# A change to a kernel

A Trainium2 kernel in raw Bass. Each change is traced through the code before it is run; then its result is given, and at the end why.

## The inputs

From the reference program:

~~~python
D_MODEL = 1024
BATCH = 1
SEQ = 256
DEPTH = 2
MEM_LEN = 256
EPS = 1e-6
N_A = DEPTH // 2
N_B = DEPTH - N_A
SSM_EXPAND = 2
D_INNER = SSM_EXPAND * D_MODEL
SSM_HEADDIM = 64
SSM_HEADS = D_INNER // SSM_HEADDIM
SSM_GROUPS = 4
SSM_HPG = SSM_HEADS // SSM_GROUPS
D_STATE = 128
D_CONV = 4
SSD_CHUNK = 256
CONV_DIM = D_INNER + 2 * SSM_GROUPS * D_STATE
IN_PROJ_DIM = D_INNER + CONV_DIM + SSM_HEADS
ATT_HEADS = 16
ATT_HEADDIM = D_MODEL // ATT_HEADS
MOBA_BLOCK = 256
MOBA_TOPK = 3
Q_CHUNK = 64
REL_BUCKETS = 32
REL_MAX_DIST = 128
MEM_HEADS = 4
MEM_HEADDIM = D_MODEL // MEM_HEADS
D_FF = -(-8 * D_MODEL // (3 * 256)) * 256
SEQ_ALIGN = 256
kernel_name = 'yoco_ssd_moba_hybrid'
_drawn_inputs = setup_inputs
def setup_inputs(seed: int = 0) -> dict:
    key = jax.random.key(seed)
    ks = jax.random.split(key, 32)
    f32 = jnp.float32
    D = D_MODEL
    def nrm(k, shape, fan_in):
        return jax.random.normal(k, shape, f32) * (fan_in ** -0.5)
    def gain(k, shape):
        return 1.0 + 0.05 * jax.random.normal(k, shape, f32)
    dt0 = jnp.exp(jax.random.uniform(ks[7], (N_A, SSM_HEADS), f32)
                  * (math.log(0.1) - math.log(0.001)) + math.log(0.001))
    dt0 = jnp.maximum(dt0, 1e-4)
    return {
        'x': jax.random.normal(ks[0], (BATCH, SEQ, D), f32),
        'mem': jax.random.normal(ks[1], (BATCH, MEM_LEN, D), f32),
        'mix_pre_g': gain(ks[2], (DEPTH, D)),
        'mix_post_g': gain(ks[3], (DEPTH, D)),
        'ssm_w_in': nrm(ks[4], (N_A, D, IN_PROJ_DIM), D),
        'ssm_conv_w': nrm(ks[5], (N_A, D_CONV, CONV_DIM), D_CONV),
        'ssm_conv_b': 0.01 * jax.random.normal(ks[6], (N_A, CONV_DIM), f32),
        'ssm_dt_bias': dt0 + jnp.log(-jnp.expm1(-dt0)),
        'ssm_a_log': jnp.log(jax.random.uniform(ks[8], (N_A, SSM_HEADS), f32, 1.0, 16.0)),
        'ssm_d': gain(ks[9], (N_A, SSM_HEADS)),
        'ssm_norm_g': gain(ks[10], (N_A, D_INNER)),
        'ssm_w_out': nrm(ks[11], (N_A, D_INNER, D), D_INNER),
        'kv_norm_g': gain(ks[12], (D,)),
        'w_kv': nrm(ks[13], (D, 2 * D), D),
        'moba_w_q': nrm(ks[14], (N_B, D, D), D),
        'moba_w_o': nrm(ks[15], (N_B, D, D), D),
        'rel_bias': 0.5 * jax.random.normal(ks[16], (REL_BUCKETS, ATT_HEADS), f32),
        'mem_norm_g': gain(ks[17], (D,)),
        'mem_pre_g': gain(ks[18], (DEPTH, D)),
        'mem_post_g': gain(ks[19], (DEPTH, D)),
        'mem_w_q': nrm(ks[20], (DEPTH, D, D), D),
        'mem_w_kv': nrm(ks[21], (DEPTH, D, 2 * D), D),
        'mem_w_o': nrm(ks[22], (DEPTH, D, D), D),
        'ffn_pre_g': gain(ks[23], (DEPTH, D)),
        'ffn_post_g': gain(ks[24], (DEPTH, D)),
        'ffn_w_gu': nrm(ks[25], (DEPTH, D, 2 * D_FF), D),
        'ffn_w_down': nrm(ks[26], (DEPTH, D_FF, D), D_FF),
    }
def setup_inputs(seed=0):
    import zlib
    import numpy as np
    out = dict(_drawn_inputs(seed))
    spreads = {}
    factors = {'ssm_conv_b': 4.614}
    for name, (base, spread) in spreads.items():
        noise = np.random.default_rng([zlib.crc32(name.encode()), seed]).standard_normal(out[name].shape)
        drawn = base * np.exp(spread * noise) if base else spread * noise
        out[name] = jnp.asarray(drawn.astype(out[name].dtype))
    for name, factor in factors.items():
        out[name] = (out[name] * factor).astype(out[name].dtype)
    return out
~~~

## The kernel

This version passes the check below. Parts that the changes do not touch are left out, as marked.

~~~python
import math
from contextlib import ExitStack
import concourse.bass as bass
from concourse import mybir
F32, F32R, BF16 = mybir.dt.float32, mybir.dt.float32r, mybir.dt.bfloat16
ALU = mybir.AluOpType
ACT = mybir.ActivationFunctionType
AX = mybir.AxisListType
P = 128
D = 1024
S = 256
ST = S // P
KD = D // P
EPS = 1e-6
DI = 2 * D
STEPS = 32
SSM_HEADS, SSM_GROUPS, NSTATE, HD = 32, 4, 128, 64
XT = DI // P
CONV = DI + 2 * SSM_GROUPS * NSTATE
CT = CONV // P
GT = XT // SSM_GROUPS
TAPS = 4
DFF = 2816
FT = DFF // P
AH = 16
# ... lines 26 to 31 stand in the diff
NEG = -1e30
BIG = 3e38
G_ROW, D_ROW, COL_ROW = 32, 64, 96
CAUS = P + S
C_ID, C_TRI, C_STEP, C_HOT, C_END = 0, P, P + S, 2 * P + S, 2 * P + 2 * S
MOBA_UNITS = [(name, i) for i in range(D // TC) for name in ("mk", "mv")]
KIND = {"xbc": "T", "z": "T", "w_out": "M", "k0": "T", "v0": "V", "q0": "T", "wo0": "M", "gu0": "T", "down0": "M",
        "mq": "T", "mk": "T", "mv": "V", "mo": "M", "k1": "T", "v1": "V", "q1": "T", "wo1": "M", "gu1": "T", "down1": "M"}
PIECES = [
    ("xbc", 0, CONV // TC), ("z", 0, DI // TC), ("k0", 0, D // TC), ("v0", 0, 2), ("w_out", 0, XT // MR), ("v0", 2, 2),
    ("q0", 0, D // TC), ("wo0", 0, KD // MR), ("k1", 0, 2), ("gu0", 0, 2 * DFF // TC), ("down0", 0, FT // MR), ("k1", 2, 2),
    ("mq", 0, D // TC), ("v1", 0, 1), *[(name, i, 1) for name, i in MOBA_UNITS], ("v1", 1, 1), ("mo", 0, KD // MR), ("v1", 2, 2),
    ("q1", 0, D // TC), ("wo1", 0, KD // MR), ("gu1", 0, 2 * DFF // TC), ("down1", 0, FT // MR),
]
HEAD = 4
LAG = 2
WARM = [5, 2, 2]
BLAG = 1
CB_STEP = 2
SSD_FILL_UNITS = [("k0", 0), ("k0", 1), ("k0", 2), ("k0", 3), ("v0", 0), ("v0", 1)]
SSD_PIECES = [(name, i, half, part) for name, i in SSD_FILL_UNITS for half in range(2) for part in range(3)]
def fill_step(n):
    return n // 2
U = {}
NAME_OF = []
for _name, _first, _count in PIECES:
    for _i in range(_first, _first + _count):
        U[(_name, _i)] = len(NAME_OF)
        NAME_OF.append((_name, _i))
NUNITS = len(NAME_OF)
Y_TAKEN = {p + LAG: (p,) for p in range(XT - 2)}
Y_TAKEN[XT] = (XT - 2, XT - 1)
Y_REST = {8: 0, 12: 1, 18: 2, 20: 3}
CAUSAL_AT = {1: 1, 5: 2, 9: 3}
SSD_SPLITS, SSD_COPIES = {}, {}
for _n, (_name, _i) in enumerate(SSD_FILL_UNITS):
    _step = fill_step(6 * _n)
    SSD_SPLITS[_step], SSD_SPLITS[_step + 1] = (U[(_name, _i)] + 2, 0), (U[(_name, _i)] + 2, 1)
    SSD_COPIES[fill_step(6 * _n + 5)] = (_name, _i)
def freed_by(name, i):
# ... lines 72 to 77 left out
V_OF = {n: v for v, n in enumerate(BANKED)}
# ... lines 79 to 89 left out
def program(nc, A, out):
# ... lines 91 to 94 left out
    def unit_source(name, i):
# ... lines 96 to 101 left out
        if name in ("v0", "v1"):
            return row_tiles(A["mem_w_kv"][int(name[1])], 0, KD, D + i * TC, TC)
# ... lines 104 to 111 left out
        if name == "mv":
            return row_tiles(A["w_kv"], 0, KD, D + i * TC, TC)
        w = {"w_out": A["ssm_w_out"][0], "wo0": A["mem_w_o"][0], "wo1": A["mem_w_o"][1], "mo": A["moba_w_o"][0],
             "down0": A["ffn_w_down"][0], "down1": A["ffn_w_down"][1]}[name]
        return row_tiles(w, i * MR, MR, 0, D)
    with ExitStack() as ctx:
# ... lines 118 to 124 left out
        def sem(name):
            return ctx.enter_context(nc.semaphore(name))
# ... lines 127 to 130 left out
        x = place("x", [P, ST, D], F32)
# ... lines 132 to 137 left out
        memV = place("memV", [P, ST, D], F32)
        post_row = place("post_row", [P, D], F32)
        pre_row = place("pre_row", [P, D], F32)
        ntmp = place("ntmp", [P, ST, D], F32)
        pick = place("pick", [P, SSM_HEADS, P], BF16, at[0] - ST * D * 4)
# ... lines 143 to 145 left out
        stats = place("stats", [P, 6, 32], F32)
# ... lines 147 to 176 left out
        mV = place("mV", [P, ST, D], F32, phase + 40960)
# ... lines 178 to 187 left out
        first_row, _ = shared("first_row", [P, D], F32, 0)
# ... lines 189 to 216 left out
        act_step = sem("act_step")
        dve_step = sem("dve_step")
        x_loaded, mem_loaded = [sem(f"x_loaded{t}") for t in range(ST)], sem("mem_loaded")
        par_loaded, const_loaded, rows_loaded = sem("par_loaded"), sem("const_loaded"), sem("rows_loaded")
        ident_loaded, dtw_loaded = sem("ident_loaded"), sem("dtw_loaded")
        first_hi, first_lo, pre_first, zeros_made = sem("first_hi"), sem("first_lo"), sem("pre_first"), sem("zeros_made")
        row_loaded = sem("row_loaded")
        cols_loaded, cols_made = sem("cols_loaded"), sem("cols_made")
        pre_loaded, post_loaded = sem("pre_loaded"), sem("post_loaded")
        consts_made = sem("consts_made")
        eps_made = sem("eps_made")
        sum_ready = sem("sum_ready")
        stat_ready = sem("stat_ready")
        x_ready = sem("x_ready")
        u_ready = sem("u_ready")
        turned = sem("turned")
        turn_hi, turn_lo = sem("turn_hi"), sem("turn_lo")
        par_cleared = sem("par_cleared")
        par_turned = sem("par_turned")
        dtw_hi_done, dtw_lo_done = sem("dtw_hi_done"), sem("dtw_lo_done")
        dt_mm, dt_copied, dt_turned = sem("dt_mm"), sem("dt_copied"), sem("dt_turned")
        dt_biased, dt_logged = sem("dt_biased"), sem("dt_logged")
        dt_ready, cum_mm, cum_hi, cum_ready = sem("dt_ready"), sem("cum_mm"), sem("cum_hi"), sem("cum_ready")
        dt_ln = sem("dt_ln")
        brow_mm, brow_ready, brow_stored = sem("brow_mm"), sem("brow_ready"), sem("brow_stored")
        conv_first, conv_silu = sem("conv_first"), sem("conv_silu")
        cb_mm, cb_ready, cb_causal, pick_made, sel_made = sem("cb_mm"), sem("cb_ready"), sem("cb_causal"), sem("pick_made"), sem("sel_made")
        xtok_mm, xtok_ready = sem("xtok_mm"), sem("xtok_ready")
        row_mm, decay_ready, mt_ready = sem("row_mm"), sem("decay_ready"), sem("mt_ready")
        y_mm, y_ready, ysq_ready, ssq_mm, rs_ready = sem("y_mm"), sem("y_ready"), sem("ysq_ready"), sem("ssq_mm"), sem("rs_ready")
        ysum_added = sem("ysum_added")
        yn_ready, y_hi_done, y_lo_done = sem("yn_ready"), sem("y_hi_done"), sem("y_lo_done")
        a_mm, a_neg, a_exp, a_norm = sem("a_mm"), sem("a_neg"), sem("a_exp"), sem("a_norm")
        a_turned, a_probT, a_out, a_hi, a_lo = sem("a_turned"), sem("a_probT"), sem("a_out"), sem("a_hi"), sem("a_lo")
        b_mm, b_read, b_neg, b_exp, b_norm = sem("b_mm"), sem("b_read"), sem("b_neg"), sem("b_exp"), sem("b_norm")
        b_turned, b_probT, b_out, b_hi, b_lo = sem("b_turned"), sem("b_probT"), sem("b_out"), sem("b_hi"), sem("b_lo")
        bias_loaded = sem("bias_loaded")
        h_hi, h_lo = sem("h_hi"), sem("h_lo")
        head_mm, head_gate, head_up = sem("head_mm"), sem("head_gate"), sem("head_up")
# ... lines 256 to 261 stand in the diff
            def mark(self, ins):
                ins.then_inc(self.sem, 1)
                self.n += 1
            def wait(self, i=0, per=0):
                self.eng.wait_ge(self.sem, self.n + i * per if per else self.n)
        TURN_GAIN = [A["mix_pre_g"][0], A["mem_norm_g"], A["mem_pre_g"][0], A["ffn_pre_g"][0],
                     A["mix_pre_g"][1], A["kv_norm_g"], A["mem_pre_g"][1], A["ffn_pre_g"][1]]
        POST_GAIN = [A["mix_post_g"][0], A["mem_post_g"][0], A["ffn_post_g"][0],
                     A["mix_post_g"][1], A["mem_post_g"][1], A["ffn_post_g"][1]]
        POST_TURN = [2, 3, 4, 6, 7, None]
        M_OF_POST = ["w_out", "wo0", "down0", "mo", "wo1", "down1"]
        def stat_col(n, t, after):
            return 4 + 4 * n + (2 * t + after if POST_TURN[n] is not None else t)
        def sums_in(c, half):
            return c + 1 if c < 4 else 2 * (c - 4) + 5 + half
        def last_unit(name):
            return max(u for (n, _), u in U.items() if n == name)
        def units_ahead(n):
            last = last_unit(M_OF_POST[n])
            return last + (2 if last + 1 < NUNITS and NAME_OF[last + 1][0] == "gu1" else 3)
        def norms_made(k):
            return 4 * (k - (k > 5))
        def added(k):
            return (GT - 1) * (k // GT) + k % GT
        def every_row(row):
            return bass.AP(row.tensor, row.offset, [[0, P]] + [list(d) for d in row.ap])
        block = ctx.enter_context(nc.Block())
        @block.sync
        def _(sp):
            def load(u):
                name, i = NAME_OF[u]
                if u >= SLOTS:
                    sp.wait_ge(w_used, u - SLOTS + 1)
                src = unit_source(name, i)
                dst = raw[:, u % SLOTS, :].rearrange("p (k n) -> p k n", n=src.shape[-1])
                sp.dma_start(dst, src).then_inc(w_loaded[u % SLOTS], 16)
            for t in range(ST):
                sp.dma_start(x[:, t, :], A["x"][0, t * P:(t + 1) * P, :]).then_inc(x_loaded[t], 16)
            sp.dma_start(const[:, 0:P], A["consts"][:, 0:P]).then_inc(ident_loaded, 16)
            load(0)
            sp.wait_ge(par_cleared, 1)
            sp.dma_start(par_rows[0:TAPS * CT, 0, :], A["ssm_conv_w"][0].rearrange("k (c p) -> (k c) p", p=P)).then_inc(par_loaded, 16)
            sp.dma_start(par_rows[0:CT, 1, :], A["ssm_conv_b"][0].rearrange("(c p) -> c p", p=P)).then_inc(par_loaded, 16)
            sp.dma_start(par_rows[G_ROW:G_ROW + XT, 1, :], A["ssm_norm_g"][0].rearrange("(c p) -> c p", p=P)).then_inc(par_loaded, 16)
            sp.dma_start(d_pair[D_ROW:D_ROW + XT, :], A["ssm_d"][0].rearrange("(c e) -> c e", e=2)).then_inc(par_loaded, 16)
            load(1)
            sp.dma_start(const[:, P:C_HOT], A["consts"][:, P:C_HOT]).then_inc(const_loaded, 16)
            sp.dma_start(dtw[:], row_tiles(w_in, 0, KD, DI + CONV, SSM_HEADS)).then_inc(dtw_loaded, 16)
            for u in range(2, SLOTS):
                load(u)
            for u in range(SLOTS, NUNITS):
                load(u)
# ... lines 314 to 322 stand in the diff
            pool.wait_ge(par_cleared, 1)
            for m in range(2):
                cols = slice(COL_ROW + m * KD, COL_ROW + m * KD + KD)
                pool.dma_start(par_rows[cols, 1, :], TURN_GAIN[4 + m].rearrange("(k p) -> k p", p=P)).then_inc(cols_loaded, 16)
            pool.wait_ge(u_ready, 1)
            pool.dma_start(dt_row[:, 0, :], every_row(A["ssm_dt_bias"][0])).then_inc(rows_loaded, 16)
            pool.dma_start(dt_row[:, 1, :], every_row(A["ssm_a_log"][0])).then_inc(rows_loaded, 16)
            pool.dma_start(relb[:], A["rel_bias"]).then_inc(rows_loaded, 16)
            pool.dma_start(hot[:], A["consts"][0:BUCKETS, C_HOT:C_END]).then_inc(rows_loaded, 16)
            pool.wait_ge(par_loaded, 64)
            pool.wait_ge(cols_loaded, 32)
            d_rows = slice(D_ROW, D_ROW + XT)
            pool.tensor_copy(par_rows[d_rows, 1, :].rearrange("c (e n) -> c e n", e=2), d_pair[d_rows, :].unsqueeze(2).broadcast_to([XT, 2, HD])).then_inc(consts_made, 1)
            pool.wait_ge(u_ready, 4)
            pool.wait_ge(w_used, 3)
            pool.dma_start(pre_row[:], every_row(TURN_GAIN[1])).then_inc(pre_loaded, 16)
            pool.dma_start(memV[:], mem_t).then_inc(mem_loaded, 16)
            pool.dma_start(post_row[:], every_row(POST_GAIN[0])).then_inc(post_loaded, 16)
            pool.wait_ge(brow_ready, 1)
            pool.dma_start(bias_rows, brows[:]).then_inc(brow_stored, 16)
            triangle = const[:, C_TRI:C_TRI + P].unsqueeze(1).broadcast_to([P, 2, P])
            def causal(g):
                pool.wait_ge(cb_ready, g + 1)
                pool.wait_ge(cb_causal, g)
                diagonal = cbT[:, g % 2, :].rearrange("p (b n) -> p b n", n=P)[:, 0:3:2, :]
                pool.tensor_tensor(diagonal, diagonal, triangle, ALU.mult).then_inc(cb_causal, 1)
            for n in range(6):
                turn = POST_TURN[n]
                if turn not in (None, 4):
                    pool.wait_ge(u_ready, norms_made(turn))
                    pool.dma_start(pre_row[:], every_row(TURN_GAIN[turn])).then_inc(pre_loaded, 16)
                if n == 0:
                    for k in range(XT):
                        if k in CAUSAL_AT:
                            causal(CAUSAL_AT[k])
                        total = ysum[:, k // GT % 2, :]
                        if k % GT:
                            if k % GT > 1:
                                pool.wait_ge(ysum_added, added(k - 1))
                            pool.wait_ge(ysq_ready, k + 1)
                            pool.tensor_tensor(total, total, ysq[:, k % 2, :], ALU.add).then_inc(ysum_added, 1)
# ... lines 364 to 369 stand in the diff
                        pool.wait_ge(w_used, last_unit("down0") + 1 + pair)
                        heads = slice(2 * pair, 2 * pair + 2)
                        for c0, c, base in ((0, S, 0), (S, P, P)):
                            src = bass.AP(bias_rows.tensor, base + pair * 6 * P, [[1, P], [3 * P, 2], [1, c]])
                            pool.dma_start(mbias[:, heads, c0:c0 + c], src).then_inc(bias_loaded, 16)
        @block.tensor
        def _(pe):
            ident = const[:, C_ID:C_ID + P]
            tri_ones = const[:, C_TRI:C_TRI + S]
            def product(dst, passes, first, last):
                for n, (a, b) in enumerate(passes):
                    ins = pe.matmul(dst, a, b, start=first and n == 0, stop=last and n == len(passes) - 1,
                                    skip_group_check=True)
                return ins
            def t_unit(u, b, act_hi, act_lo, halves=range(2), i=0, per=0, turn=None):
                slot = u % SLOTS
                pe.wait_ge(w_hi_done, i * per + (u + 1) if per else u + 1)
                if turn:
                    pe.wait_ge(turn_hi, 4 * turn + 4)
                for c in halves:
                    for k in range(KD):
                        cols = slice(k * TC + c * P, k * TC + (c + 1) * P)
                        pe.matmul(bank[:, b, c * S:(c + 1) * S], hi[:, slot, cols], act_hi[:, k, :],
                                  start=c == halves[0] and k == 0, stop=False, skip_group_check=True)
                if turn:
                    turn_done(turn)
                for c in halves:
                    for k in range(KD):
                        cols = slice(k * TC + c * P, k * TC + (c + 1) * P)
                        pe.matmul(bank[:, b, c * S:(c + 1) * S], hi[:, slot, cols], act_lo[:, k, :],
                                  start=False, stop=False, skip_group_check=True)
                pe.wait_ge(w_lo_done, i * per + (u + 1) if per else u + 1)
                for c in halves:
                    for k in range(KD):
                        cols = slice(k * TC + c * P, k * TC + (c + 1) * P)
                        ins = pe.matmul(bank[:, b, c * S:(c + 1) * S], lo[:, slot, cols], act_hi[:, k, :],
                                        start=False, stop=k == KD - 1, skip_group_check=True)
                return ins
            def first_unit():
                for k in range(KD):
# ... lines 410 to 455 left out
            def v_products(slot, b, act, w, halves, first=False, last=False, rows=range(KD)):
                for t in halves:
                    for k in rows:
                        cols = slice(k * TC, (k + 1) * TC)
                        ins = pe.matmul(bank[:, b, t * TC:(t + 1) * TC], act[:, k, t * P:(t + 1) * P], w[:, slot, cols],
                                        start=first and t == halves[0] and k == 0, stop=last and k == KD - 1, skip_group_check=True)
                return ins
            def v_unit(u, b, act_hi, act_lo, halves=range(2)):
# ... lines 464 to 467 left out
                return v_products(u % SLOTS, b, act_hi, lo, halves, last=True)
# ... lines 469 to 492 left out
            def fill_piece(n):
# ... lines 494 to 504 left out
                if KIND[name] == "T":
                    ins = t_products(slot, b, act, w, half, first=part == 0, last=part == 2)
                else:
                    ins = v_products(slot, b, act, w, [half], first=part == 0, last=part == 2)
                if half and part == 2:
                    ins.then_inc(w_used, 1)
            def t_products(slot, b, act, w, c, first=False, last=False):
                for k in range(KD):
                    cols = slice(k * TC + c * P, k * TC + (c + 1) * P)
                    ins = pe.matmul(bank[:, b, c * S:(c + 1) * S], w[:, slot, cols], act[:, k, :],
                                    start=first and k == 0, stop=last and k == KD - 1, skip_group_check=True)
# ... lines 516 to 528 left out
            def m_part(name, act_hi, act_lo, ready, last_y=None):
                n = last_unit(name) - U[(name, 0)] + 1
                def part(i, t, half, r):
                    u, k = U[(name, i)], i * MR + r
                    ah, al = act_hi[:, k, t * P:(t + 1) * P], act_lo[:, k, t * P:(t + 1) * P]
                    cols = slice(r * D + half * 512, r * D + half * 512 + 512)
# ... lines 535 to 558 left out
            def turn(k, name=None, i=0, tokens=range(ST)):
                for t in tokens:
# ... lines 561 to 564 left out
                    for half in range(2):
                        pe.wait_ge(u_ready, norms_made(k) + 2 * t + half + 1)
                        for q in range(4):
                            c = (half * 4 + q) * P
                            ins = pe.transpose(bank[:, 4 + 2 * t + half, q * P:(q + 1) * P], ntmp[:, t, c:c + P], ident)
# ... lines 570 to 572 left out
            def wo1_products(i, tokens, halves, rows=range(MR)):
                u = U[("wo1", i)]
                for t in tokens:
                    for r in rows:
                        k = i * MR + r
                        ah, al = actT_hi[:, k, t * P:(t + 1) * P], actT_lo[:, k, t * P:(t + 1) * P]
                        for half in halves:
                            cols = slice(r * D + half * 512, r * D + half * 512 + 512)
# ... lines 581 to 785 left out
            def staggered_feed_forward():
                u0 = U[("gu1", 0)]
                first_rows, other_rows = range(KD // 2), range(KD // 2, KD)
                def first_tokens(i, last=True):
# ... lines 790 to 798 left out
                    if i == 0:
                        first_tokens_low(0)
                        pe.wait_ge(turn_lo, 4 * 7 + 2)
                        v_products(slot, b, actT_lo, hi, [0], last=True).then_inc(head_mm, 1)
                    else:
                        v_products(slot, b, actT_lo, hi, [0])
                def first_tokens_low(i):
                    pe.wait_ge(w_lo_done, u0 + i + 1)
                    return v_products((u0 + i) % SLOTS, (2, 3, 0, 1)[i], actT_hi, lo, [0], last=i > 0)
                def second_tokens(i):
# ... lines 809 to 820 left out
                    v_products(slot, b, actT_lo, hi, [1], last=True).then_inc(w_used, 1)
# ... lines 822 to 862 left out
            for s in range(pairs + BLAG + 1):
# ... lines 864 to 880 left out
                if BLAG <= s < pairs + BLAG:
# ... lines 882 to 885 left out
                    for a in range(2):
                        for n, c in enumerate((S, 0, P)):
# ... lines 888 to 909 left out
        def _(act):
# ... lines 911 to 929 left out
            def statistic_halves(c, t, src, *ready):
                first, first_mean = small[:, 2 + t:3 + t], small[:, 4 + t:5 + t]
                for half, (s, count) in enumerate(ready):
                    cols = slice(half * 512, half * 512 + 512)
                    act.wait_ge(s, count)
                    act.activation(ntmp[:, t, cols], src[:, cols], ACT.Square,
                                   accum_out=stats[:, 0, c:c + 1] if half else first).then_inc(sum_ready, 1)
                    act.wait_ge(sum_ready, sums_in(c, half))
                    if half == 0:
                        own.mark(act.activation(first_mean, first, ACT.Identity, bias=eps_col, scale=1.0 / D))
                own.wait()
                own.mark(act.activation(stats[:, 1, c:c + 1], stats[:, 0, c:c + 1], ACT.Ln, bias=first_mean, scale=1.0 / D))
                own.wait()
                act.activation(stats[:, 2, c:c + 1], stats[:, 1, c:c + 1], ACT.Exp, scale=-0.5).then_inc(stat_ready, 1)
            def statistic(c, t, src):
                act.activation(ntmp[:, t, :], src, ACT.Square, accum_out=stats[:, 0, c:c + 1]).then_inc(sum_ready, 1)
                act.wait_ge(sum_ready, c + 1)
                own.mark(act.activation(stats[:, 1, c:c + 1], stats[:, 0, c:c + 1], ACT.Ln, bias=eps_col, scale=1.0 / D))
                own.wait()
                act.activation(stats[:, 2, c:c + 1], stats[:, 1, c:c + 1], ACT.Exp, scale=-0.5).then_inc(stat_ready, 1)
# ... lines 950 to 992 left out
            def norms_ahead():
                act.preload_act_table_set("natural_log_exp_and_others")
                last = last_unit("wo1")
                statistic_halves(stat_col(4, 0, 0), 0, msum[0], (m_quarter, 13), (m_quarter, 14))
                statistic_halves(stat_col(4, 0, 1), 0, x[:, 0, :], (x_ready, 17), (x_ready, 18))
                hi_upto(last + 1)
                turn(7, actT_hi, [0])
                hi_upto(last + 2)
                statistic_halves(stat_col(4, 1, 0), 1, msum[1], (m_quarter, 15), (w_used, last + 1))
                hi_upto(last + 3)
                head_cast(last + 4)
                statistic_halves(stat_col(4, 1, 1), 1, x[:, 1, :], (x_ready, 19), (x_ready, 20))
            def norms(n):
                act.preload_act_table_set("natural_log_exp_and_others")
                last = last_unit(M_OF_POST[n])
                statistic_halves(stat_col(n, 0, 0), 0, msum[0], (m_quarter, 3 * n + 1), (m_quarter, 3 * n + 2))
                hi_upto(last + 2)
                if POST_TURN[n] is not None:
                    statistic_halves(stat_col(n, 0, 1), 0, x[:, 0, :], (x_ready, 4 * n + 1), (x_ready, 4 * n + 2))
                statistic_halves(stat_col(n, 1, 0), 1, msum[1], (m_quarter, 3 * n + 3), (w_used, last + 1))
                if POST_TURN[n] is not None:
# ... lines 1014 to 1017 left out
                    statistic_halves(stat_col(n, 1, 1), 1, x[:, 1, :], (x_ready, 4 * n + 3), (x_ready, 4 * n + 4))
                if units_ahead(n) > last + 2:
# ... lines 1020 to 1136 left out
            def memory_attention(layer):
                copies(f"q{layer}", 0)
                for s in range(MH + 3):
                    if s + 1 < MH:
                        copies(f"q{layer}", s + 1)
                    if s < MH:
                        n, b = layer * MH + s, 4 + s % 2
                        act.wait_ge(a_neg, n + 1)
                        for t in range(ST):
                            col = 2 * s + t
                            ins = act.activation(prob[:, s % 2, t, :], bank[:, b, t * S:(t + 1) * S], ACT.Exp,
                                                 bias=mstat[:, 1, col:col + 1], scale=(D // MH) ** -0.5,
# ... lines 1149 to 1217 left out
            copy_out("k1", 3)
            copies("mq", 0, 1, 2, 3)
            act.wait_ge(w_used, U[("mq", 3)] + 1)
            turn_scaled(1)
            copies("v1", 0)
            copies("mk", 0)
            hi_upto(U[MOBA_UNITS[1]] + 1)
            pairs = AH // 2
            for s in range(pairs + BLAG + 2):
                unit = MOBA_UNITS[s + 1] if s + 1 < len(MOBA_UNITS) else ("v1", 1) if s == pairs else None
                if unit:
                    copy_out(*unit)
                    if s < pairs:
                        hi_upto(U[unit] + 2)
                if s < pairs:
                    act.wait_ge(b_neg, s + 1)
                    for t, c0, c1 in ((1, 0, S), (0, S, CAUS)):
                        for a in range(2):
                            h = 2 * s + a
                            ins = act.activation(sc[:, s % 3, a, c0:c1], sc[:, s % 3, a, c0:c1], ACT.Exp,
                                                 bias=bstat[:, 1, t, h:h + 1], accum_out=bstat[:, 2, t, h:h + 1])
                    ins.then_inc(b_exp, 1)
                if s > BLAG + 1:
                    p = s - BLAG - 2
                    act.wait_ge(b_out, p + 1)
                    src = reversed_last(bank[:, 2 + p % 2, 0:S].rearrange("p (t n) -> p t n", n=P))
                    act.activation(oT_hi[:, p, :].rearrange("p (t n) -> p t n", n=P), src, ACT.Copy).then_inc(b_hi, 1)
                if BLAG <= s < pairs + BLAG:
                    p = s - BLAG
                    act.wait_ge(b_turned, p + 1)
                    act.activation(scT[:, p % 2], bank[:, 6:8, 0:CAUS], ACT.Copy).then_inc(b_probT, 1)
                if s == pairs:
                    hi_upto(U[unit] + 2)
            m_part("mo")
            norms(3)
            copy_out("v1", 2)
            turn(6, actT_hi, [1])
            copy_out("v1", 3)
            memory_attention(1)
            m_part("wo1")
# ... lines 1258 to 1263 stand in the diff
            done = [0]
            def lo_unit(u, i=0, per=0):
                dve.wait_ge(w_hi_done, i * 4 + (u + 1) if per else u + 1)
                s = u % SLOTS
                dve.tensor_tensor(lo[:, s, :], raw[:, s, :], hi[:, s, :].bitcast(F32), ALU.subtract).then_inc(w_lo_done, 1)
            def lo_part(u, part):
                assert u == done[0]
                cols = slice(part * UNIT // 2, (part + 1) * UNIT // 2)
                s = u % SLOTS
                if part == 0 and u:
                    dve.wait_ge(w_hi_done, u + 1)
                elif u == 0:
                    dve.wait_ge((first_hi, w_hi_done)[part], 1)
                ins = dve.tensor_tensor(lo[:, s, cols], raw[:, s, cols], hi[:, s, cols].bitcast(F32), ALU.subtract)
                if part:
                    ins.then_inc(w_lo_done, 1)
                    done[0] += 1
                elif u == 0:
                    ins.then_inc(first_lo, 1)
            def lo_upto(u):
                while done[0] <= min(u, NUNITS - 1):
                    lo_unit(done[0])
                    done[0] += 1
            def tiles(b):
                return bank[:, b, :].rearrange("p (c n) -> p c n", n=S)
            def inverse_rms(c, gains=None):
                total, _, r, v, step, result = [stats[:, n, c:c + 1] for n in range(6)]
                t = (c - 4) % 4 // 2 if c < 24 else c - 24
                total0, v0 = small[:, 2 + t:3 + t], small[:, 6 + t:7 + t]
                dve.wait_ge(sum_ready, sums_in(c, 0))
                if c < 4:
                    own.mark(dve.tensor_scalar(v, total, -0.5 / D, -0.5 * EPS, ALU.mult, ALU.add))
                else:
                    own.mark(dve.tensor_scalar(v0, total0, -0.5 / D, -0.5 * EPS, ALU.mult, ALU.add))
                    if gains:
                        gains(0)
                    dve.wait_ge(sum_ready, sums_in(c, 1))
                    own.wait()
                    own.mark(dve.tensor_scalar(v, total, -0.5 / D, v0, ALU.mult, ALU.add))
                    if gains:
# ... lines 1304 to 1306 left out
                own.mark(dve.scalar_tensor_tensor(out=step, in0=r, scalar=v, in1=r, op0=ALU.mult, op1=ALU.mult))
                own.wait()
                own.mark(dve.tensor_scalar(result, step, 1.5, r, ALU.add, ALU.mult))
                own.wait()
            def normalise(k, c, t, src):
                inverse_rms(c)
                if k == 4:
                    for half in range(2):
                        cols = slice(half * 512, half * 512 + 512)
                        dve.tensor_scalar(ntmp[:, t, cols], src[:, t, cols], stats[:, 5, c:c + 1], None, ALU.mult).then_inc(u_ready, 1)
# ... lines 1317 to 1319 left out
                for half in range(2):
                    cols = slice(half * 512, half * 512 + 512)
                    dve.scalar_tensor_tensor(out=ntmp[:, t, cols], in0=src[:, t, cols], scalar=stats[:, 5, c:c + 1],
                                             in1=pre_row[:, cols] if k else bank[:, half, :], op0=ALU.mult, op1=ALU.mult).then_inc(u_ready, 1)
            def turn_scaled(m, tokens=range(ST)):
                dve.wait_ge(cols_made, 1)
                for t in tokens:
                    for half in range(2):
                        dve.wait_ge(turn_hi, 4 * (4 + m) + 2 * t + half + 1)
                        for q in range(4):
                            k = half * 4 + q
                            part = (slice(None), k, slice(t * P, (t + 1) * P))
                            ins = dve.scalar_tensor_tensor(out=actT_lo[part], in0=bank[:, 4 + 2 * t + half, q * P:(q + 1) * P],
                                                           scalar=gain_cols[:, m, k:k + 1], in1=actT_hi[part].bitcast(F32),
                                                           op0=ALU.mult, op1=ALU.subtract)
                        ins.then_inc(turn_lo, 1)
            def turn(k, dst_hi, dst_lo, tokens=range(ST)):
                for t in tokens:
                    for half in range(2):
                        dve.wait_ge(turn_hi, 4 * k + 2 * t + half + 1)
                        part = (slice(None), slice(half * 4, half * 4 + 4), slice(t * P, (t + 1) * P))
                        dve.tensor_tensor(dst_lo[part], bank[:, 4 + 2 * t + half, :].rearrange("p (q n) -> p q n", n=P),
                                          dst_hi[part].bitcast(F32), ALU.subtract).then_inc(turn_lo, 1)
            def m_part(name):
                lo_upto(last_unit(name) + (name != "wo1"))
            def head_cast(u):
                cols = slice(UNIT // 2, UNIT)
                dve.wait_ge(w_loaded[u % SLOTS], 16 * (u // SLOTS + 1))
                dve.wait_ge(w_hi_done, u)
                dve.tensor_copy(hi[:, u % SLOTS, cols], raw[:, u % SLOTS, cols]).then_inc(w_hi_done, 1)
            def update(n):
                for t in range(ST):
                    c = stat_col(n, t, 0)
                    if t == 0:
                        dve.wait_ge(post_loaded, 16 * (n + 1))
                    def gains(half):
                        cols = slice(half * 512, half * 512 + 512)
                        own.mark(dve.tensor_tensor(ntmp[:, t, cols], bank[:, 4 + 2 * t + half, :], post_row[:, cols], ALU.mult))
                    if t and POST_TURN[n] == 7:
                        lo_upto(last_unit("wo1") + 1)
# ... lines 1360 to 1367 stand in the diff
                        turn_scaled(0, [0])
                    elif t and POST_TURN[n] not in (None, 7):
                        turn(POST_TURN[n], actT_hi, actT_lo, [0])
                    if t == 0 and POST_TURN[n] != 7:
                        lo_upto(last_unit(M_OF_POST[n]) + 2)
                    if t and POST_TURN[n] == 7:
                        head_cast(last_unit("wo1") + 4)
                    if POST_TURN[n] is not None:
                        normalise(POST_TURN[n], stat_col(n, t, 1), t, x)
                    if t and POST_TURN[n] == 7:
                        lo_part(last_unit("wo1") + 3, 0)
                if units_ahead(n) > last_unit(M_OF_POST[n]) + 2:
                    lo_upto(units_ahead(n))
            def fills(name, *units):
                for i in units:
                    lo_upto(U[(name, i)] + 2)
            dve.memset(cum3[:], 0.0).then_inc(zeros_made, 1)
            dve.memset(ones_row[:], 1.0).then_inc(zeros_made, 1)
            dve.memset(par_rows[:], 0.0).then_inc(par_cleared, 1)
            own.mark(dve.memset(one_col, 1.0))
            own.wait()
            dve.memset(eps_col, EPS).then_inc(eps_made, 1)
            for t in range(ST):
                normalise(0, t, t, x)
            dve.wait_ge(w_loaded[0], 16)
            dve.tensor_copy(hi[:, 0, 0:UNIT // 2], raw[:, 0, 0:UNIT // 2]).then_inc(first_hi, 1)
            turn(0, actT_hi, actT_lo)
            lo_part(0, 0)
            lo_part(0, 1)
            dve.wait_ge(par_turned, 1)
            dve.tensor_copy(cw[:, 0:TAPS * CT], bank[:, 3, 0:TAPS * CT])
            dve.tensor_copy(cw[:, TAPS * CT:TAPS * CT + CT], bank[:, 3, P:P + CT])
            dve.tensor_copy(gT[:], bank[:, 3, P + G_ROW:P + G_ROW + XT])
            dve.tensor_copy(gain_cols[:].rearrange("p m k -> p (m k)"), bank[:, 3, P + COL_ROW:P + COL_ROW + 2 * KD]).then_inc(cols_made, 1)
            dve.tensor_copy(dT[:], bank[:, 3, P + D_ROW:P + D_ROW + XT]).then_inc(t_out["dve"], 1)
            lo_upto(1)
            dve.wait_ge(const_loaded, 16)
            step_rows = slice(P - STEPS, P)
            for col in (0, S):
                dve.tensor_scalar(cum3[step_rows, col:col + P], const[step_rows, C_STEP:C_STEP + P], 0.0, None, ALU.min)
            thirds = [const[:, C_ID + n * SSM_HEADS:C_ID + (n + 1) * SSM_HEADS] for n in range(3)]
            own.mark(dve.tensor_tensor(sel_bf[:], thirds[0], thirds[1], ALU.add))
            own.wait()
            dve.tensor_tensor(sel_bf[:], sel_bf[:], thirds[2], ALU.add).then_inc(sel_made, 1)
            def steps_biased():
# ... lines 1413 to 1417 left out
                dve.tensor_tensor(dtc[:, 1], dt_raw, bias_row, ALU.add).then_inc(dt_biased, 1)
            def steps_ready():
                dve.wait_ge(dt_logged, 1)
                own.mark(dve.tensor_scalar(dtc[:, 5], dtc[:, 3], 1.0, None, ALU.add))
# ... lines 1422 to 1427 left out
                own.mark(dve.tensor_tensor(dtc[:, 6], dtc[:, 6], dtc[:, 2], ALU.mult))
                own.wait()
                own.mark(dve.tensor_tensor(dtc[:, 6], dtc[:, 6], dtc[:, 4], ALU.add))
                own.wait()
                own.mark(dve.scalar_tensor_tensor(out=dtc[:, 5], in0=dtc[:, 1], scalar=0.0, in1=dtc[:, 6], op0=ALU.max, op1=ALU.add))
# ... lines 1433 to 1435 left out
                for t in range(ST):
                    ins = dve.scalar_tensor_tensor(out=adt3[:, t], in0=dtc[:, 5, t:t + 1, :].broadcast_to([P, 3, SSM_HEADS]), scalar=-1.0,
                                                   in1=dt_row[:, 1:2, :].broadcast_to([P, 3, SSM_HEADS]), op0=ALU.mult, op1=ALU.mult)
# ... lines 1439 to 1441 left out
            with dve.Fori(0, 3) as i:
                n0 = own.n
                per = 8
                for j in range(4):
                    lo_unit(2 + j, i, 4)
                    dve.wait_ge(conv_first, i * 4 + (j + 1))
                    for tap in (2, 1, 0):
# ... lines 1449 to 1451 left out
                        for c in range(2):
                            acc = conv_acc[:, j % 2, c, back:S]
                            ins = dve.scalar_tensor_tensor(out=acc, in0=tiles(j)[:, c, 0:S - back],
                                                           scalar=cw[:, bass.ds(i * 8 + (tap * CT + 2 * j + c), 1)],
                                                           in1=acc, op0=ALU.mult, op1=ALU.add)
# ... lines 1457 to 1463 left out
            for i in range(DI // TC):
# ... lines 1465 to 1472 left out
                if i == 5:
                    dve.wait_ge(cum_mm, 1)
                    dve.wait_ge(dt_ln, 1)
                    own.mark(dve.scalar_tensor_tensor(out=dtc[:, 7], in0=bank[:, 2, 0:ST * SSM_HEADS].rearrange("p (t h) -> p t h", t=ST),
                                                      scalar=-1.0, in1=dtc[:, 3], op0=ALU.mult, op1=ALU.add))
# ... lines 1478 to 1498 left out
            dve.tensor_tensor(diagonal, diagonal, triangle, ALU.mult).then_inc(cb_causal, 1)
            for j in range(XT + LAG + 3):
                c = j - LAG
                if j < XT:
# ... lines 1503 to 1506 left out
                    dve.scalar_tensor_tensor(out=mt[:, j % 3], in0=mt[:, j % 3], scalar=BIG,
                                             in1=cbT[:, g % 2:g % 2 + 1, :].broadcast_to([P, 2, CAUS]),
                                             op0=ALU.min, op1=ALU.mult).then_inc(mt_ready, 1)
                for pair in Y_TAKEN.get(j, ()):
                    dve.wait_ge(y_mm, pair + 1)
                    own.mark(dve.scalar_tensor_tensor(out=xbc[:, pair, :], in0=xbc[:, pair, :], scalar=dT[:, pair:pair + 1],
                                                      in1=bank[:, 3 + pair % 2 * 3, 0:S], op0=ALU.mult, op1=ALU.add))
                    own.wait()
                    dve.tensor_tensor(z[:, pair, :], z[:, pair, :], xbc[:, pair, :], ALU.mult).then_inc(y_ready, 1)
                if c == XT + 1:
                    lo_upto(U[("w_out", 3)])
                if c > 1 and c % GT == 1:
# ... lines 1519 to 1521 left out
                    for k in range(g * GT, (g + 1) * GT):
                        ins = dve.scalar_tensor_tensor(out=z[:, k, :], in0=z[:, k, :], scalar=gT[:, k:k + 1],
                                                       in1=rs[:, 1, :], op0=ALU.mult, op1=ALU.mult)
# ... lines 1525 to 1535 left out
            def memory_attention(layer):
                scale = (D // MH) ** -0.5
                fills(f"q{layer}", 0)
                for s in range(MH + 3):
# ... lines 1540 to 1543 left out
                    if s < MH:
# ... lines 1545 to 1547 left out
                        dve.tensor_scalar(mstat[:, 1, cols], mstat[:, 0, cols], -scale, None, ALU.mult).then_inc(a_neg, 1)
                    if s < MH:
# ... lines 1550 to 1552 left out
                        for t in range(ST):
                            ins = dve.tensor_scalar(prob[:, s % 2, t, :], prob[:, s % 2, t, :], mstat[:, 3, 2 * s + t:2 * s + t + 1], None, ALU.mult)
# ... lines 1555 to 1562 left out
            def feed_forward(layer):
# ... lines 1564 to 1567 left out
                def head_value(t, p):
# ... lines 1569 to 1571 left out
                    dve.tensor_tensor(hval[:, p, t, :], bank[:, b, t * TC:(t + 1) * TC], gate[:, p, t, :], ALU.mult).then_inc(head_up, 1)
# ... lines 1573 to 1589 left out
                def unit(j, i, per, tile):
# ... lines 1591 to 1598 left out
                    dve.tensor_reduce(dst[:, b], halves, AX.X, ALU.add).then_inc(t_out["dve"], 1)
                    if j % 2:
                        dve.wait_ge(t_out["dve"], i * 4 + (d0 + j + 1) if per else d0 + j + 1)
                        dve.wait_ge(gate_ready, i * 2 + (h0 + j // 2 + 1) if per else h0 + j // 2 + 1)
                        dve.tensor_tensor(hval[:, b], hval[:, b], gate[:, b], ALU.mult).then_inc(h_ready, 1)
# ... lines 1604 to 1635 left out
            def read_scores(s):
# ... lines 1637 to 1639 left out
                dve.scalar_tensor_tensor(out=sc[:, s % 3], in0=bank[:, 4:6, 0:CAUS], scalar=HD ** -0.5,
                                         in1=mbias[:, 2 * s:2 * s + 2, :], op0=ALU.mult, op1=ALU.add).then_inc(b_read, 1)
# ... lines 1642 to 1646 left out
                dve.tensor_scalar(bstat[:, 1, :, heads], bstat[:, 0, :, heads], -1.0, None, ALU.mult).then_inc(b_neg, 1)
            for s in range(pairs + BLAG + 2):
# ... lines 1649 to 1656 left out
                if s < pairs:
# ... lines 1658 to 1662 left out
                    for t, c0, c1 in ((1, 0, S), (0, S, CAUS)):
                        for a in range(2):
                            h = 2 * p + a
                            ins = dve.tensor_scalar(sc[:, p % 3, a, c0:c1], sc[:, p % 3, a, c0:c1], bstat[:, 3, t, h:h + 1], None, ALU.mult)
# ... lines 1667 to 1703 left out
def kernel(**inputs):
# ... lines 1705 to 1711 left out
    A = {}
    for name in _INS + ["consts"]:
        a = arrays[f"in_{name}_dram"]
        A[name] = nc.dram_tensor(f"in_{name}_dram", a.shape, _mybir.dt.from_np(a.dtype), kind="ExternalInput").ap()
    out = nc.dram_tensor("out_0_dram", (1, S, D), F32, kind="ExternalOutput").ap()
# ... lines 1717 to 1719 left out
~~~

## The check

Each version is built for the chip and then run in the instruction-level simulator with its race detector on. The run must end, and the outputs must be finite and agree with the reference within bounds. A version can fail by a data race, a semaphore race, a deadlock, NaN or inf, wrong values, a read of memory that it has not written, or a refusal by the build. The simulator fills memory that was never written with NaN and refuses most reads of bytes that still belong to an earlier tile. The race detector takes semaphore waits and drains, with what follows from them, as order. Queue order serves between TensorE's matmuls and transposes, except in the row-tile case below; on another engine it does not order a compute instruction's write after an earlier compute instruction's read, whatever the distance. It also counts as data races, when nothing orders them, two engines on one PSUM bank and 32-partition quadrant, reads included; two matmuls from different row tiles of one tiling mode into one bank and quadrant; and two Pool instructions in which different Q7 cores both read or both write the same 16 partitions, the cores being counted from each operand's start partition. A wait on an engine's compute instruction covers its earlier compute instructions. Most reads of SBUF or PSUM bytes last written under another tensor's name are refused, padding included.

## Change 1, to the kernel above

~~~diff
--- before.py
+++ after.py
@@ -26,6 +26,7 @@
 MH = 4
 BUCKETS, MAX_DIST = 32, 128
 SLOTS = 4
+SHARE = 256
 UNIT = 2048
 TC = UNIT // KD
 MR = UNIT // D
@@ -256,6 +257,7 @@
         head_turned, head_hi, head_lo = sem("head_turned"), sem("head_hi"), sem("head_lo")
         gate_ready, h_ready = sem("gate_ready"), sem("h_ready")
         stored = sem("stored")
+        last_root, share_ready = sem("last_root"), sem("share_ready")
         class Own:
             def __init__(self, eng, s):
                 self.eng, self.sem, self.n = eng, s, 0
@@ -314,9 +316,9 @@
             for t in range(ST):
                 for half in range(2):
                     sp.wait_ge(x_ready, 4 * (len(POST_GAIN) - 1) + 2 * t + half + 1)
-                    cols = slice(half * 512, half * 512 + 512)
+                    cols = slice(SHARE if t == ST - 1 and half == 0 else half * 512, half * 512 + 512)
                     sp.dma_start(out[0, t * P:(t + 1) * P, cols], x[:, t, cols]).then_inc(stored, 16)
-            sp.wait_ge(stored, 16 * 2 * ST)
+            sp.wait_ge(stored, 16 * (2 * ST + 1))
         @block.gpsimd
         def _(pool):
             mem_t = A["mem"][0].rearrange("(t p) n -> p t n", p=P)
@@ -364,6 +366,11 @@
                 if n < 5:
                     pool.wait_ge(x_ready, 4 * n + 4)
                     pool.dma_start(post_row[:], every_row(POST_GAIN[n + 1])).then_inc(post_loaded, 16)
+                if n == 5:
+                    c = stat_col(5, ST - 1, 0)
+                    pool.wait_ge(last_root, 1)
+                    pool.scalar_tensor_tensor(out=x[:, ST - 1, 0:SHARE], in0=ntmp[:, ST - 1, 0:SHARE], scalar=stats[:, 5, c:c + 1],
+                                              in1=x[:, ST - 1, 0:SHARE], op0=ALU.mult, op1=ALU.add).then_inc(share_ready, 1)
                 if n == 2:
                     pool.wait_ge(brow_stored, 16)
                     for pair in range(AH // 2):
@@ -1258,6 +1265,8 @@
             norms_ahead()
             feed_forward(1)
             norms(5)
+            act.wait_ge(share_ready, 1)
+            act.dma_start(out[0, (ST - 1) * P:ST * P, 0:SHARE], x[:, ST - 1, 0:SHARE]).then_inc(stored, 16)
         @block.vector
         def _(dve):
             own = Own(dve, dve_step)
@@ -1360,8 +1369,10 @@
                         turn(7, actT_hi, actT_lo, [0])
                         lo_upto(last_unit("wo1") + 2)
                     inverse_rms(c, gains)
-                    for half in range(2):
-                        cols = slice(half * 512, half * 512 + 512)
+                    last = n == len(POST_GAIN) - 1 and t == ST - 1
+                    if last:
+                        dve.tensor_copy(stats[:, 5, c:c + 1], stats[:, 5, c:c + 1]).then_inc(last_root, 1)
+                    for cols in ((slice(SHARE, 512), slice(512, D)) if last else (slice(0, 512), slice(512, D))):
                         dve.scalar_tensor_tensor(out=x[:, t, cols], in0=ntmp[:, t, cols], scalar=stats[:, 5, c:c + 1],
                                                  in1=x[:, t, cols], op0=ALU.mult, op1=ALU.add).then_inc(x_ready, 1)
                     if t and POST_TURN[n] == 4:
~~~

### Trace

1. The hunks in the diff's order.
 - The constant `SHARE = 256` is added.
 - Semaphores `last_root` and `share_ready` are added.
 - On SP, the store of token tile 1, half 0 shrinks from columns 0:512 to 256:512, and the final wait rises from 64 to 80 on `stored`.
 - On Pool, at n = 5, there is a wait on `last_root`, then a `scalar_tensor_tensor` over `x[:, 1, 0:256]` with `ntmp[:, 1, 0:256]` and `stats[:, 5, c]`. It increments `share_ready`.
 - On ACT, after `norms(5)`, there is a wait on `share_ready` and a DMA of `x[:, 1, 0:256]` to `out[0, 128:256, 0:256]`, adding 16 to `stored`.
 - On DVE, in `update`, `last` is true only for n = 5, t = 1. It adds `tensor_copy(stats[:, 5, c:c+1], stats[:, 5, c:c+1])` with `last_root`, and the x update covers 256:512 and 512:1024.

2. Does the store cover the output exactly once? For t = 0, SP stores 0:512 and 512:1024. For t = 1, half 0 gives `slice(256, 512)` and half 1 gives `slice(512, 1024)`. ACT stores 0:256 of t = 1. The three column ranges of tile 1 are disjoint and together make 1024, so every output byte has one writer.

3. Are the `x_ready` counts still right? SP waits for 4·5 + 2t + half + 1, which is 21, 22, 23 and 24. DVE at n = 5 increments twice for t = 0 and twice for t = 1, because the tuple has two slices in either branch. Count 23 comes after x[256:512] and 24 after x[512:1024]. These match the ranges that SP sends.

4. Does `stored` reach its total? SP issues four DMAs of 16 and ACT one, so 80, and the wait is 16·(2·2 + 1) = 80. Only the full total is waited for, so no subset of increments can meet it early. Several DMAs share this semaphore, but the wait is for all of them, so the shared-semaphore hazard does not arise.

5. Can the new waits form a cycle? DVE raises `last_root` after `inverse_rms(25, gains)`, with c = `stat_col(5, 1, 0)` = 4 + 20 + 1 = 25. Pool waits for it, then raises `share_ready`, and ACT waits for that after `norms(5)`. DVE's `inverse_rms` needs `sum_ready` from ACT, which `norms(5)` issues before the new ACT wait. No DVE instruction waits on `share_ready`. The chain runs ACT to DVE to Pool to ACT without closing. Pool's earlier iterations end with `post_loaded` for n = 4, which waits on x_ready of 20, reached before update 5.

6. Is the Pool operation ordered with what it reads? `ntmp[:, 1, 0:512]` is written by `gains(0)` on DVE, marked on `own`, before the end of `inverse_rms`. `x[:, 1, 0:256]` was last written by update 4 on DVE. `stats[:, 5, 25]` is written by DVE. One `last_root` increment on a later DVE instruction covers its earlier ones, so `pool.wait_ge(last_root, 1)` orders all three reads. Earlier readers of x, such as ACT's `statistic_halves` on x for normalisation, are waited on through `sum_ready` before update 5.

7. Do other engines touch Pool's bytes afterwards? DVE at t = 1 reads `ntmp` and x from column 256 on, so it stays clear of 0:256. ACT's DMA waits on `share_ready`. On `stats[:, 5, 25]` Pool and the following DVE operations only read. The Pool output starts at partition 0 like its inputs, so each core stays on its own sixteen partitions.

8. Are the operands legal? All Pool operands are fp32 in SBUF, and PSUM is not touched. The scalar is a [P, 1] operand. The Trainium skill does not say whether Pool has `scalar_tensor_tensor`; it names tensor_tensor, tensor_copy and memset there. Nothing printed gives a ground for refusal. A plain DMA from ACT is the hardware path, with no cast.

9. The neighbours of the added DVE copy come next. Before it, `inverse_rms` ends with `own.mark(dve.tensor_scalar(result, step, 1.5, r, ALU.add, ALU.mult))` and `own.wait()`, so `result`, which is `stats[:, 5, c]`, has landed when the copy reads it. Copying the column onto itself is one instruction with equal source and destination, and it changes no value.

10. What stands after it? The copy writes `stats[:, 5, 25]`. The very next DVE instruction is `dve.scalar_tensor_tensor(out=x[:, t, cols], in0=ntmp[:, t, cols], scalar=stats[:, 5, c:c + 1], ...)` with cols = 256:512. It reads that column as its pointer scalar. The `then_inc(last_root, 1)` is waited on by Pool alone. There is no `own.mark`, no `own.wait()`, no wait on `last_root` by DVE, and no drain between the two.

11. Could the DVE queue order it? The Trainium skill's VectorE page says that the pipeline flush between operations is not a visibility fence: a [P, 1] statistic used as the very next operation's scalar was read stale when no semaphore stood between. That is exactly this shape. The check takes semaphore waits and drains as order and grants queue order to TensorE instructions. The printed code elsewhere puts `own.wait()` between such pairs, including the one just before the copy.

12. Does the equal value excuse it? The old bytes equal the new ones, so a stale read would still give the right number. The detector judges accesses and not values, so a write at [P, 1] and an unordered read of those bytes remain a race. The second operation, over 512:1024, also reads the column with no wait after the copy.

13. Could another wait be covering the pair? The list between the copy and the operation is empty: the `for cols in (...)` tuple adds only Python. The last `own.wait()` precedes the copy and cannot cover it. The suspicion stands.

14. Weighing: counts, coverage, cross-engine order and liveness close. The unguarded read of `stats[:, 5, 25]` straight after the copy on VectorE happens on every schedule. The remaining doubt is whether Pool's operation is refused at build, for which no line speaks. The forecast is a data race reported on that column.

Verdict before the run: it fails with a data race (chance of passing: 8 in 100).

### Result

The version was refused by the build.

~~~text
ValueError: I-522: Engine Pool is invalid for TensorScalarPtr instruction. Must be DVE. A scalar_tensor_tensor runs only on the Vector engine (DVE), and the compiler refuses the program. Use nc.vector.scalar_tensor_tensor
  line 1728, in kernel: program(nc, A, out)
  line 322, in program: @block.gpsimd
  line 372, in _: pool.scalar_tensor_tensor(out=x[:, ST - 1, 0:SHARE], in0=ntmp[:, ST - 1, 0:SHARE], scalar=stats[:, 5, c:c + 1],
~~~

## Trying a fix

The message refuses `pool.scalar_tensor_tensor` at line 372: TensorScalarPtr on engine Pool must be DVE. Change 1 put that form on Pool to compute `ntmp * stats[:, 5, c:c + 1] + x`; step 8 saw no ground for refusal. This repair keeps the 256 columns on Pool with a form it has. `pool.tensor_tensor` is already used, and the root column can be broadcast along them. Product and sum then need a wait between them: `share_ready` counts both, and ACT must wait for 2. Step 9's copy carries a second fault, found in steps 10 to 13: the next DVE operation reads the rewritten column unordered. A DVE wait on `last_root` directly after the copy mends it.

~~~diff
--- before.py
+++ after.py
@@ -370,6 +370,9 @@
                     c = stat_col(5, ST - 1, 0)
                     pool.wait_ge(last_root, 1)
-                    pool.scalar_tensor_tensor(out=x[:, ST - 1, 0:SHARE], in0=ntmp[:, ST - 1, 0:SHARE], scalar=stats[:, 5, c:c + 1],
-                                              in1=x[:, ST - 1, 0:SHARE], op0=ALU.mult, op1=ALU.add).then_inc(share_ready, 1)
+                    pool.tensor_tensor(ntmp[:, ST - 1, 0:SHARE], ntmp[:, ST - 1, 0:SHARE],
+                                       stats[:, 5, c:c + 1].broadcast_to([P, SHARE]), ALU.mult).then_inc(share_ready, 1)
+                    pool.wait_ge(share_ready, 1)
+                    pool.tensor_tensor(x[:, ST - 1, 0:SHARE], ntmp[:, ST - 1, 0:SHARE],
+                                       x[:, ST - 1, 0:SHARE], ALU.add).then_inc(share_ready, 1)
                 if n == 2:
                     pool.wait_ge(brow_stored, 16)
@@ -1266,5 +1269,5 @@
             feed_forward(1)
             norms(5)
-            act.wait_ge(share_ready, 1)
+            act.wait_ge(share_ready, 2)
             act.dma_start(out[0, (ST - 1) * P:ST * P, 0:SHARE], x[:, ST - 1, 0:SHARE]).then_inc(stored, 16)
         @block.vector
@@ -1373,4 +1376,5 @@
                     if last:
                         dve.tensor_copy(stats[:, 5, c:c + 1], stats[:, 5, c:c + 1]).then_inc(last_root, 1)
+                        dve.wait_ge(last_root, 1)
                     for cols in ((slice(SHARE, 512), slice(512, D)) if last else (slice(0, 512), slice(512, D))):
                         dve.scalar_tensor_tensor(out=x[:, t, cols], in0=ntmp[:, t, cols], scalar=stats[:, 5, c:c + 1],
~~~

Both Pool operations are fp32 `tensor_tensor` in SBUF, starting at partition 0, with a wait between them. Pool now also writes `ntmp[:, 1, 0:256]`, whose earlier ACT and DVE writes precede `last_root`; DVE reads only from column 256 afterwards. `share_ready` ends at 2, as ACT expects, and the self-wait on `last_root` follows its own increment. The remaining risk is the broadcast of a [P, 1] slice or a left-out later user of these bytes; a pass is likely. Chance of passing: 87 in 100.

The patched version passed the check.

The run confirms that the build accepts both Pool `tensor_tensor` calls with the broadcast root and that the check finds no fault in the whole; the patched version was not run on a chip. The patch cures the refusal and keeps the share on Pool, giving up the fused operation for two with a wait. No run tested `dve.wait_ge(last_root, 1)` alone; an untried alternative is to drop the self-copy and `last_root` and let Pool wait for `x_ready` to reach 23, since the update that raises it comes after the root is complete.

## Why change 1 failed

An instruction must be one that its engine accepts, whatever its shapes, memory or order. The rule is the build message's, raised while the Pool program is traced, so no race could be judged. Before the change these columns were updated inside DVE's own loop, on the engine the message requires, and the root was read after the `own.wait()` that ends `inverse_rms`.

On a chip. The build refuses this version, so no program exists and nothing reaches a chip.

The trace in hindsight. Step 8 met the fatal line and let it go. It concluded "Nothing printed gives a ground for refusal", so missing evidence was taken as permission. The printed kernel offered a hint, though no proof: before the change its printed Pool compute calls are `tensor_copy` and `tensor_tensor`, while every printed `scalar_tensor_tensor` is issued by `dve`. An instruction new to an engine deserved real weight in the forecast, and a refusal at build precedes any race.

Steps 9 to 14 named a second fault, and it was the forecast outcome, yet the build stopped first and the race detector never judged it. The VectorE page supports the hazard of that instruction shape. The patched version keeps the copy and waits after it, so its pass shows the guarded pair clean and does not prove that the unguarded one would have been reported. Step 2's coverage and step 4's total of 80 recount correctly.

To carry over. When a change moves an instruction to an engine that never issues it in the printed kernel, settle whether that engine accepts the instruction before tracing its order; `scalar_tensor_tensor` is refused on Pool.
